# A change to a kernel

A Trainium2 kernel in Tile for eight cores. Each change is traced through the code before it is run; then its result is given, and at the end why.

## The reference

~~~python
import math
import jax, jax.numpy as jnp
from jax import lax
import numpy as np
D_MODEL = 2048
BATCH = 1
SEQ = 256
DEPTH = 1
CHUNK = 64
EPS = 1e-6
ATTN_WIDTH = D_MODEL // 2
HEAD_DIM = 64
N_Q_HEADS = ATTN_WIDTH // HEAD_DIM
N_KV_HEADS = max(1, N_Q_HEADS // 8)
Q_PER_KV = N_Q_HEADS // N_KV_HEADS
WINDOW = 128
WINDOW_CHUNKS = max(1, WINDOW // CHUNK)
KEY_BLOCK = WINDOW_CHUNKS * CHUNK
RET_WIDTH = D_MODEL - ATTN_WIDTH
RET_HEAD_DIM = 256
N_RET_HEADS = RET_WIDTH // RET_HEAD_DIM
D_FF = 4 * D_MODEL
KV_WIDTH = N_KV_HEADS * HEAD_DIM
IN_COLS = ATTN_WIDTH + 2 * KV_WIDTH + 4 * RET_WIDTH
N_MOD = 6
kernel_name = "hybrid_swa_sink_retention_block"
def _alibi_slopes(n_heads):
    return np.array([2.0 ** (-8.0 * (h + 1) / n_heads) for h in range(n_heads)], dtype=np.float32)
def _retention_log_gammas(n_heads):
    return np.log(1.0 - 2.0 ** (-5.0 - np.arange(n_heads, dtype=np.float64))).astype(np.float32)
def rmsnorm(x, g):
    xf = x.astype(jnp.float32)
    y = xf * lax.rsqrt(jnp.mean(xf * xf, axis=-1, keepdims=True) + EPS)
    return (y * g.astype(jnp.float32)).astype(x.dtype)
def modulate(h, shift, scale):
    return h * (1.0 + scale[:, None, :]) + shift[:, None, :]
def _band(t, n_chunks):
    parts = []
    for w in range(WINDOW_CHUNKS - 1, -1, -1):
        shifted = jnp.pad(t, ((0, 0), (w, 0), (0, 0), (0, 0), (0, 0)))[:, :n_chunks]
        parts.append(shifted)
    return jnp.concatenate(parts, axis=2)
def sliding_window_attention(q, k, v, sinks):
    b, t = q.shape[0], q.shape[1]
    n_chunks = t // CHUNK
    qc = q.reshape(b, n_chunks, CHUNK, N_KV_HEADS, Q_PER_KV, HEAD_DIM)
    kb = _band(k.reshape(b, n_chunks, CHUNK, N_KV_HEADS, HEAD_DIM), n_chunks)
    vb = _band(v.reshape(b, n_chunks, CHUNK, N_KV_HEADS, HEAD_DIM), n_chunks)
    scores = jnp.einsum('bcqhgd,bckhd->bchgqk', qc, kb).astype(jnp.float32) * (HEAD_DIM ** -0.5)
    q_pos = (WINDOW_CHUNKS - 1) * CHUNK + np.arange(CHUNK)
    k_pos = np.arange(KEY_BLOCK)
    dist = jnp.asarray(np.abs(q_pos[:, None] - k_pos[None, :]).astype(np.float32))
    slopes = jnp.asarray(_alibi_slopes(N_Q_HEADS)).reshape(N_KV_HEADS, Q_PER_KV)
    scores = scores - slopes[:, :, None, None] * dist
    key_chunk = jnp.arange(n_chunks)[:, None] - (WINDOW_CHUNKS - 1) + jnp.asarray(k_pos // CHUNK)[None, :]
    valid = (key_chunk >= 0)[None, :, None, None, None, :]
    scores = jnp.where(valid, scores, jnp.float32(-1e30))
    s = sinks.astype(jnp.float32).reshape(N_KV_HEADS, Q_PER_KV)[None, None, :, :, None, None]
    m = jnp.maximum(jnp.max(scores, axis=-1, keepdims=True), s)
    p = jnp.exp(scores - m)
    probs = p / (jnp.sum(p, axis=-1, keepdims=True) + jnp.exp(s - m))
    out = jnp.einsum('bchgqk,bckhd->bcqhgd', probs.astype(v.dtype), vb)
    return out.reshape(b, t, N_Q_HEADS * HEAD_DIM)
def retention(q, k, v):
    b, t = q.shape[0], q.shape[1]
    n_chunks = t // CHUNK
    f32 = jnp.float32
    def to_chunks(a):
        return a.astype(f32).reshape(b, n_chunks, CHUNK, N_RET_HEADS, RET_HEAD_DIM).transpose(1, 0, 3, 2, 4)
    qc, kc, vc = to_chunks(q), to_chunks(k) * (RET_HEAD_DIM ** -0.5), to_chunks(v)
    log_g = jnp.asarray(_retention_log_gammas(N_RET_HEADS))
    idx = jnp.arange(CHUNK, dtype=f32)
    intra_decay = jnp.exp(log_g[:, None, None] * jnp.abs(idx[:, None] - idx[None, :]))
    cross_decay = jnp.exp(log_g[:, None] * (idx + 1.0))
    state_decay = jnp.exp(log_g[:, None] * (CHUNK - 1.0 - idx))
    chunk_decay = jnp.exp(log_g * CHUNK)
    def step(state, xs):
        qi, ki, vi = xs
        a = jnp.einsum('bhqd,bhkd->bhqk', qi, ki) * intra_decay[None]
        o = jnp.einsum('bhqk,bhkv->bhqv', a, vi)
        o = o + jnp.einsum('bhqd,bhdv->bhqv', qi, state) * cross_decay[None, :, :, None]
        state = state * chunk_decay[None, :, None, None] + jnp.einsum(
            'bhkd,bhkv->bhdv', ki * state_decay[None, :, :, None], vi)
        return state, o
    s0 = jnp.zeros((b, N_RET_HEADS, RET_HEAD_DIM, RET_HEAD_DIM), f32)
    _, outs = lax.scan(step, s0, (qc, kc, vc))
    return outs.transpose(1, 0, 3, 2, 4).reshape(b, t, N_RET_HEADS, RET_HEAD_DIM)
def head_group_norm(y, g):
    mu = jnp.mean(y, axis=-1, keepdims=True)
    var = jnp.mean(jnp.square(y - mu), axis=-1, keepdims=True)
    yn = (y - mu) * lax.rsqrt(var + EPS)
    return yn.reshape(y.shape[0], y.shape[1], -1) * g.astype(jnp.float32)
def setup_float32(seed: int = 0) -> dict:
    key = jax.random.key(0)
    ks = jax.random.split(key, 16)
    f32 = jnp.float32
    nrm = lambda k, shape, s: jax.random.normal(k, shape, f32) * s
    return {
        "x": nrm(ks[0], (BATCH, SEQ, D_MODEL), 1.0),
        "c": nrm(ks[1], (BATCH, D_MODEL), 1.0),
        "w_ada": nrm(ks[2], (DEPTH, D_MODEL, N_MOD * D_MODEL), 0.5 * D_MODEL ** -0.5),
        "b_ada": nrm(ks[3], (DEPTH, N_MOD * D_MODEL), 0.01),
        "g_mix": 1.0 + nrm(ks[4], (DEPTH, D_MODEL), 0.02),
        "w_in": nrm(ks[5], (DEPTH, D_MODEL, IN_COLS), D_MODEL ** -0.5),
        "beta_attn": 1.0 + nrm(ks[6], (DEPTH, ATTN_WIDTH), 0.02),
        "sinks": nrm(ks[7], (DEPTH, N_Q_HEADS), 1.0),
        "g_ret": 1.0 + nrm(ks[8], (DEPTH, RET_WIDTH), 0.02),
        "w_out": nrm(ks[9], (DEPTH, D_MODEL, D_MODEL), D_MODEL ** -0.5),
        "g_ffn": 1.0 + nrm(ks[10], (DEPTH, D_MODEL), 0.02),
        "w1": nrm(ks[11], (DEPTH, D_MODEL, D_FF), D_MODEL ** -0.5),
        "w2": nrm(ks[12], (DEPTH, D_FF, D_MODEL), D_FF ** -0.5),
        "g_final": 1.0 + nrm(ks[13], (D_MODEL,), 0.02),
    }
def reference_float32(x, c, w_ada, b_ada, g_mix, w_in, beta_attn, sinks, g_ret, w_out, g_ffn, w1, w2, g_final):
    b, t, _ = x.shape
    for layer in range(DEPTH):
        mod = c @ w_ada[layer] + b_ada[layer]
        sh1, sc1, gt1, sh2, sc2, gt2 = jnp.split(mod, N_MOD, axis=-1)
        h = modulate(rmsnorm(x, g_mix[layer]), sh1, sc1)
        proj = h @ w_in[layer]
        cuts = np.cumsum([ATTN_WIDTH, KV_WIDTH, KV_WIDTH, RET_WIDTH, RET_WIDTH, RET_WIDTH])
        qa, ka, va, qr, kr, vr, gr = jnp.split(proj, cuts, axis=-1)
        ya = sliding_window_attention(
            qa.reshape(b, t, N_Q_HEADS, HEAD_DIM),
            ka.reshape(b, t, N_KV_HEADS, HEAD_DIM),
            va.reshape(b, t, N_KV_HEADS, HEAD_DIM),
            sinks[layer]) * beta_attn[layer]
        yr = retention(qr.reshape(b, t, N_RET_HEADS, RET_HEAD_DIM),
                       kr.reshape(b, t, N_RET_HEADS, RET_HEAD_DIM),
                       vr.reshape(b, t, N_RET_HEADS, RET_HEAD_DIM))
        yr = (jax.nn.silu(gr.astype(jnp.float32)) * head_group_norm(yr, g_ret[layer])).astype(x.dtype)
        y = jnp.concatenate([ya.astype(x.dtype), yr], axis=-1) @ w_out[layer]
        x = x + gt1[:, None, :] * y
        h2 = modulate(rmsnorm(x, g_ffn[layer]), sh2, sc2)
        f = jnp.square(jax.nn.relu(h2 @ w1[layer])) @ w2[layer]
        x = x + gt2[:, None, :] * f
    return rmsnorm(x, g_final)
_drawn_inputs = setup_float32
def setup_float32(seed=0):
    import zlib
    import numpy as np
    out = dict(_drawn_inputs(seed))
    spreads = {}
    factors = {'b_ada': 2.878,
     'g_mix': 5.408,
     'beta_attn': 25.723,
     'sinks': 8.0,
     'g_ret': 38.336,
     'g_ffn': 18.901,
     'g_final': 7.88}
    for name, (base, spread) in spreads.items():
        noise = np.random.default_rng([zlib.crc32(name.encode()), seed]).standard_normal(out[name].shape)
        drawn = base * np.exp(spread * noise) if base else spread * noise
        out[name] = __import__('jax').numpy.asarray(drawn.astype(out[name].dtype))
    for name, factor in factors.items():
        out[name] = (out[name] * factor).astype(out[name].dtype)
    return out
def setup_inputs():
    return {k: jnp.asarray(v).astype(jnp.bfloat16) for k, v in setup_float32(0).items()}
def reference(**inputs):
    out = reference_float32(**{k: v.astype(jnp.float32) for k, v in inputs.items()})
    return jax.tree.map(lambda v: v.astype(jnp.bfloat16), out)
~~~

## The kernel

This version passes the check below. Parts that the changes do not touch are left out, as marked.

~~~python
import numpy as np
import ml_dtypes
import concourse.bass as bass
from concourse import mybir
from concourse.kernels.custom_comms.operand import DstId, remote_transfer
from concourse.libnrt import PhysicalAddress
from concourse.replica_groups import get_dma_mask_from_physical, logical_to_physical_core_id
BF = mybir.dt.bfloat16
F32 = mybir.dt.float32
ALU = mybir.AluOpType
ACTF = mybir.ActivationFunctionType
AX = mybir.AxisListType
CORES = ("core_a", "core_b", "hbm")
EPS = 1e-6
def input_shard_spec():
    return {
        "w_out": (None, None, CORES),
        "w1": (None, None, CORES),
        "w2": (None, CORES, None),
        "g_ffn": (None, CORES),
        "g_final": (CORES,),
    }
def _slopes():
    slopes = np.array([2.0 ** (-8.0 * (h + 1) / 16) for h in range(16)], dtype=np.float32)
    return -np.repeat(slopes.reshape(8, 2), 64, axis=1).reshape(8, 128, 1)
def _decay():
    log_g = np.log(1.0 - 2.0 ** (-5.0 - np.arange(4, dtype=np.float64))).astype(np.float32)
    k = np.arange(256)[:, None]
    q = np.arange(256)[None, :]
    out = np.zeros((8, 128, 2, 128), np.float32)
    for r in range(8):
        h, p = r // 2, r % 2
        m = np.exp(log_g[h].astype(np.float64) * np.abs(q - k)) * (k // 64 <= q // 64) / 16.0
        m = m[:, 128 * p:128 * p + 128]
        out[r] = m.reshape(2, 128, 128).transpose(1, 0, 2)
    return out.astype(ml_dtypes.bfloat16)
def kernel(tc, ins, outs):
# ... lines 38 to 43 left out
    with tc.sbuf_pool(name="sb", bufs=1) as sb, tc.psum_pool(name="ps", bufs=7) as ps, tc.manual_schedule():
        def T(shape, dt, name):
            return sb.tile(shape, dt, name=name)
        def bank(dt=F32):
            return ps.tile([128, 512 if dt == F32 else 1024], dt, name="bank", tag="bank")
        def peer(arm, rank):
            phys = logical_to_physical_core_id(arm.logical - arm.logical % 8 + rank, arm.node_id_4)
            return PhysicalAddress.from_phys(phys, node_id=arm.node_id_4), get_dma_mask_from_physical(int(arm) % 128, phys)
        def arms():
            for arm in tc.SwitchCoreId([mybir.EngineType.Pool], n=256):
                yield arm, arm.logical % 8
        scratch = ps.tile([128, 512], F32, name="scratch", tag="scratch", bufs=1)
        V, S, G, P = nc.vector, nc.scalar, nc.gpsimd, nc.tensor
# ... lines 57 to 59 left out
        def rsqrt(dst, src, scale):
            S.activation(dst, src, ACTF.Ln, bias=epsc[0:dst.shape[0], :], scale=scale)
            S.activation(dst, dst, ACTF.Exp, scale=-0.5)
        busy = T([128, 512], BF, "busy")
        V.memset(busy[:], 0.0)
        def warm(n, cols=512):
            for _ in range(n):
                P.matmul(scratch[:, 0:cols], busy[:, 0:128], busy[:, 0:cols], start=True, stop=True)
        modr = T([128, 8, 2, 2], F32, "modr")
        d1 = T([128, 12, 128], BF, "d1")
        d2 = T([128, 3, 256], F32, "d2")
        ya = T([128, 8, 256], BF, "ya")
        yr = T([128, 8, 2, 128], BF, "yr")
        uu = T([128, 8, 2, 258], BF, "uu")
        ssr = T([8, 2, 256], BF, "ssr")
        fr0 = [T([128, 8, 128], BF, f"fr0{h}") for h in range(2)]
        fr1a = T([128, 8, 128], BF, "fr1a")
        fr1c = T([128, 8, 64], BF, "fr1c")
        fr1b = T([128, 8, 64], BF, "fr1b")
        gall = T([128, 8, 64], F32, "gall")
        fin = [T([128, 8, 132], F32, f"fin{t}") for t in range(2)]
        xs = T([128, 2, 2048], BF, "xs")
        ad1 = sb.tile([128, 16, 2, 256], BF, name="ad1", tag="tA")
        wi = sb.tile([128, 3, 16, 256], BF, name="wi", tag="tB")
        wo = T([128, 16, 256], BF, "wo")
        ad2a = sb.tile([128, 2, 16, 256], BF, name="ad2a", tag="tC")
        ad2b = T([128, 2, 16, 256], BF, "ad2b")
        w1 = T([128, 16, 1024], BF, "w1s")
        with tc.collective(
            replica_groups=[list(range(8))],
            shared_outs=[t[:] for t in (modr, d1, d2, ya, yr, uu, ssr, fr0[0], fr0[1], fr1a, fr1c, fr1b, gall, fin[0], fin[1])],
            sems=18,
        ) as cc:
            sems = list(cc.sems)
            queue = []
            def hold(name, *insts):
                for i_ in insts:
                    tc.add_manual_dep(named[name], i_.ins.name, mybir.DependencyInfo(mybir.DependencyClass.Sync, mybir.DependencyReason.DATA))
            named = {}
            def load(name, dst, src, depth=4):
                ins = nc.sync.dma_start(out=dst, in_=src).ins
                if len(queue) >= depth:
                    tc.add_manual_dep(ins, queue[-depth].name, mybir.DependencyInfo(mybir.DependencyClass.Sync, mybir.DependencyReason.DATA))
                if name not in ("gretb", "decay", "xo"):
                    queue.append(ins)
                named[name] = ins
            for t in range(2):
                load(f"x{t}", xs[:, t, :], x[0, 128 * t:128 * t + 128, :])
            allp = nc.partition_id()
            pid = apid = gpid = allp
            par, hd, ghd = pid % 2, pid // 2, pid // 2
            wa = w_ada[0].rearrange("(k p) (m c) -> p k m c", p=128, m=6)
            for v in (1, 0):
                for kk in range(4):
                    load(f"ad1{v}{kk}", ad1[:, 4 * kk:4 * kk + 4, v, :], wa[:, 4 * kk:4 * kk + 4, v, bass.ds(pid * 256, 256)])
            wv = w_in[0].rearrange("(k p) c -> p k c", p=128)
            offs = [1280 + par * 2048 + hd * 256, 2304 + par * 2048 + hd * 256, par * 1024 + hd * (1 - par) * 256]
            def load_wi(b):
                for kk in range(4):
                    load(f"wi{b}{kk}", wi[:, b, 4 * kk:4 * kk + 4, :], wv[:, 4 * kk:4 * kk + 4, bass.ds(offs[b], 256)])
            alibi = T([128, 448], F32, "alibi")
            decay = T([128, 2, 128], BF, "decay")
# ... lines 122 to 129 left out
            for kk in range(4):
                load(f"wo{kk}", wo[:, 4 * kk:4 * kk + 4, :], wov[:, 4 * kk:4 * kk + 4, :])
            load("gretb", gretb[:], ins["g_ret"][0:1, bass.ds(hd * 256, 256)].broadcast_to([128, 256]))
            load("decay", decay[:], decay_d[:, :, :, :].rearrange("r p a b -> r p (a b)")[bass.ds(pid, 1)].rearrange("r p (a b) -> (r p) a b", a=2))
            def load_ada(i, a=0, b=4):
                m = (2, 4, 3, 5)[i]
                for kk in range(a, b):
                    load(f"ad2{i}{kk}", (ad2a, ad2b)[i // 2][:, i % 2, 4 * kk:4 * kk + 4, :], wa[:, 4 * kk:4 * kk + 4, m, bass.ds(pid * 256, 256)])
            for i in range(3):
                load_ada(i)
            w1v = ins["w1"][0].rearrange("(r j p) c -> p j r c", j=2, p=128)
            w1j = w1[:].rearrange("p (r j) c -> p j r c", j=2)
            for i in range(4):
                for kk in range(4):
                    j, h = kk // 2, kk % 2
                    load(f"w1{i}{kk}", w1j[:, j, 4 * h:4 * h + 4, 256 * i:256 * i + 256], w1v[:, j, 4 * h:4 * h + 4, 256 * i:256 * i + 256])
            rows = T([48, 128], BF, "rows")
            rows2 = T([16, 128], BF, "rows2")
            ident32 = T([128, 128], F32, "ident32")
# ... lines 149 to 154 left out
            for m in range(2):
                S.dma_start(out=rows[32 + 2 * m:34 + 2 * m, :], in_=bt[m, bass.ds(apid, 1), :].rearrange("r (j q) -> (r j) q", j=2))
            S.dma_start(out=rows[16:32, :], in_=ins["g_mix"][0].rearrange("(k p) -> k p", p=128))
            gfinb = T([128, 256], BF, "gfinb")
            sink = T([128, 1], BF, "sink")
            bias5 = T([128, 256], BF, "bias5")
            G.memset(bias5[:], 0.0)
            G.dma_start(out=bias5[0:1, :], in_=ins["b_ada"][0:1, bass.ds(gpid * 256 + 5 * 2048, 256)])
            for i, m in enumerate((2, 4, 3)):
                G.dma_start(out=rows2[2 * i:2 * i + 2, :], in_=bt[m, bass.ds(gpid, 1), :].rearrange("r (j q) -> (r j) q", j=2))
            G.tensor_copy(xo[:, 0, :], xs[:, 0, bass.ds(gpid * 256, 256)])
            G.dma_start(out=rows2[8:10, :], in_=ins["g_ffn"][0].rearrange("(j q) -> j q", j=2))
            G.dma_start(out=rows2[10:11, :], in_=ins["beta_attn"][0:1, bass.ds(gpid * 128, 128)])
            for s in range(2):
                G.dma_start(out=sink[64 * s:64 * s + 64, :], in_=ins["sinks"][0:1, bass.ds(gpid * 2 + s, 1)].broadcast_to([64, 1]))
            G.tensor_copy(xo[:, 1, :], xs[:, 1, bass.ds(gpid * 256, 256)])
            G.dma_start(out=nsl[:], in_=slope_d[:, :, :][bass.ds(gpid, 1)].rearrange("r p a -> (r p) a"))
            for s in range(2):
                for c0, n, base, step in ((0, 1, 0, 64), (64, 2, 64, -64), (192, 2, 0, 64), (320, 2, 64, -64)):
                    G.iota(alibi[64 * s:64 * s + 64, c0:c0 + 64 * n], [[step, n], [-1, 64]], base=base, channel_multiplier=1, allow_small_or_imprecise_dtypes=True)
            ss = T([128, 4], F32, "ss")
            rs1 = T([128, 2], F32, "rs1")
# ... lines 177 to 180 left out
            def squares(t):
                jv = jvs[t]
                S.activation(jv[:, 0:1280], xs[:, t, 0:1280], ACTF.Square, accum_out=ss[:, 2 * t:2 * t + 1])
                V.scalar_tensor_tensor(jv[:, 1280:2048], xs[:, t, 1280:2048], 1.0, xs[:, t, 1280:2048], ALU.mult, ALU.mult, accum_out=ss[:, 2 * t + 1:2 * t + 2])
            def invrms(t):
                V.tensor_tensor(ss[:, 2 * t:2 * t + 1], ss[:, 2 * t:2 * t + 1], ss[:, 2 * t + 1:2 * t + 2], ALU.add)
                rsqrt(rs1[:, t:t + 1], ss[:, 2 * t:2 * t + 1], 1.0 / 2048)
            def flip(t, k0=0, k1=16):
                for k in range(k0, k1):
                    P.transpose(xt[k // 4][:, (k % 4) * 256 + 128 * t:(k % 4) * 256 + 128 * t + 128], xn[:, t, 128 * k:128 * k + 128], ident[:])
# ... lines 191 to 193 left out
            V.tensor_copy(ident32[:], ident[:])
            V.tensor_scalar(xn[:, 0, :], xs[:, 0, :], rs1[:, 0:1], None, ALU.mult)
            rt = bank(BF)
            P.transpose(rt[:, 0:48], rows[:], ident[0:48, 0:48])
# ... lines 198 to 208 left out
            def gemv(dst, w, k0, k1, first, last):
                for k in range(k0, k1):
                    for j in range(2):
                        last_ = P.matmul(dst[:, j:j + 1], w[:, k, 128 * j:128 * j + 128], colc[:, k:k + 1], start=(first and k == k0 and j == 0), stop=(last and k == k1 - 1), skip_group_check=True)
                return last_
            mp = bank()
            def mod1(v, kk):
                return gemv(mp[:, 2 * v:2 * v + 2], ad1[:, :, v, :], 4 * kk, 4 * kk + 4, v == 1 and kk == 0, kk == 3)
# ... lines 217 to 229 left out
            inc = cc.remote_dma_broadcast_einops(modr[:].rearrange("p r v j -> p r (v j)"), modc[:], remote_sem=sems[0], repeat="R p f -> S p R f")
            cc.wait_inc(sems[0], inc, acquire=[modr[:]])
            gsc = T([128, 8, 2], F32, "gsc")
            V.scalar_tensor_tensor(gsc[:], modr[:, :, 1, :], 1.0, colc[:, 16:32].rearrange("p (r j) -> p r j", j=2), ALU.add, ALU.mult)
# ... lines 234 to 241 left out
            s1 = sb.tile([128, 8, 128], BF, name="s1", tag="tE")
            s2 = sb.tile([128, 2, 256], F32, name="s2", tag="tD")
            def pair_send(sem, make):
                for arm, me in arms():
                    out_ = []
                    for e in range(2):
                        pa, mask = peer(arm, me - me % 2 + e)
                        dst, src = make(me % 2, e)
                        out_.append(remote_transfer(dst_ids=[DstId(rid=pa.rid, pnc=pa.pnc)], dma_engine_mask=mask & (0xFF if e == 0 else 0xFF00), remote_sem=sem.sem, src=src, dst=dst))
                    cc.remote_dma_fused(out_)
            def project(pj, b, k0, k1):
                for k in korder[k0:k1]:
                    for m in range(2):
                        last_ = P.matmul(pj[m][:, 0:256], wi[:, b, k, 128 * m:128 * m + 128], ht[:, k, :], start=(k == 0), stop=(k == 15))
                return last_
            def evac(pj, b):
                for d, eng in ((0, V.tensor_copy), (1, S.copy)):
                    eng(s1[:, 4 * b:4 * b + 4, :].rearrange("p (t d) f -> p t d f", d=2)[:, :, d], pj[d][:, 0:256].rearrange("p (t f) -> p t f", t=2))
# ... lines 260 to 267 left out
            pair_send(sems[1], lambda q, e: (d1[:, 8:12, :], s1[:, 0:4, :]) if q else (d1[:, 0:2, :], s1[:, 2 * e:2 * e + 2, :]))
            cc.wait_inc(sems[2], 16, acquire=[d2[:]])
            kp = bank()
            P.matmul(kp[:, 0:256], pick[:], d2[:, 1, :], start=True, stop=True)
# ... lines 272 to 295 left out
            project(pj1, 1, 4, 12)
            cc.wait_inc(sems[1], 16, acquire=[d1[:, 0:2, :], d1[:, 8:12, :]])
            vt = bank(BF)
            for t in range(2):
# ... lines 300 to 318 left out
            V.tensor_copy(col2[:], rt2[:, 0:16])
            V.tensor_tensor(rsum[:], rsum[:], es[:], ALU.add)
            V.reciprocal(rsum[:], rsum[:])
            warm(2)
            pt = bank(BF)
            for c, (o, n) in enumerate(segs):
                V.tensor_scalar(pr[:, o:o + n], pr[:, o:o + n], rsum[:, c:c + 1], None, ALU.mult)
            for c, (o, n) in enumerate(segs):
                P.transpose(pt[0:n, 128 * c:128 * c + 128], pr[:, o:o + n], ident[:])
# ... lines 328 to 331 left out
            def mod2(i):
                gemv(ap[:, 2 * i:2 * i + 2], (ad2a, ad2b)[i // 2][:, i % 2], 0, 16, i == 0, True)
            mod2(0)
            cc.wait_inc(sems[13], 16, acquire=[d1[:, 2:8, :]])
            gt = bank(BF)
            for d in range(2):
# ... lines 338 to 343 left out
            for c in range(4):
                n = 64 if c == 0 else 128
                vi = (0, 0, 2, 1)[c]
                for a in range(2):
                    P.matmul(yp[64 * a:64 * a + 64, 64 * c:64 * c + 64], vas[0:n, vi, :], pts[0:n, c, 64 * a:64 * a + 64], start=True, stop=True)
            thg = sb.tile([128, 2, 256], F32, name="thg", tag="tF")
            th, gate = thg[:, 0, :], thg[:, 1, :]
# ... lines 351 to 353 left out
            V.tensor_scalar(th, gx, -87.0, None, ALU.max)
            V.tensor_tensor(sm[:], st[:, 0:256].rearrange("p (a b) -> p a b", a=2), decay[:], ALU.mult)
            S.activation(th, th, ACTF.Exp, scale=-1.0)
            S.activation(yas[:], yp[:, 0:256], ACTF.Copy, scale=col2[:, 10:11])
            inc_a = cc.remote_dma_broadcast_einops(ya[:], yas[:], remote_sem=sems[4], repeat="R p f -> S p R f")
            S.activation(th, th, ACTF.Ln, bias=1.0)
            S.activation(th, th, ACTF.Exp, scale=-1.0)
            op = bank()
            for t in range(2):
                P.matmul(op[:, 0:256], sm[:, t, :], vv[:, t, :], start=(t == 0), stop=(t == 1))
            V.tensor_tensor(gate, gx, gretb[:], ALU.mult)
            bn = T([128, 6], F32, "bn")
            mv = T([128, 2], F32, "mv")
            rr = T([128, 1], F32, "rr")
            b_ = V.bn_stats(bn[:], op[:, 0:256])
            hold("ad222", b_)
            V.bn_aggr(mv[:], bn[:])
            rsqrt(rr[:], mv[:, 1:2], 1.0)
            V.scalar_tensor_tensor(gate, op[:, 0:256], mv[:, 0:1], gate, ALU.subtract, ALU.mult)
            yro = T([128, 256], BF, "yro")
            V.scalar_tensor_tensor(yro[:], gate, rr[:], th, ALU.mult, ALU.mult)
            warm(5)
            yt = bank(BF)
            for d in range(2):
                P.transpose(yt[:, 128 * d:128 * d + 128], yro[:, 128 * d:128 * d + 128], ident[:])
            yrs = T([128, 2, 128], BF, "yrs")
            hold("ad223", S.copy(yrs[:].rearrange("p a b -> p (a b)"), yt[:, 0:256]))
            inc = cc.remote_dma_broadcast_einops(yr[:], yrs[:], remote_sem=sems[3], repeat="R p d f -> S p R d f")
            mod2(1)
            xtp = bank(BF)
            for j in range(2):
                for t in range(2):
                    P.transpose(xtp[:, 256 * j + 128 * t:256 * j + 128 * t + 128], xo[:, t, 128 * j:128 * j + 128], ident[:])
            S.preload_act_table_set("abs_reciprocal_sqrt_and_small")
            xto = T([128, 2, 256], BF, "xto")
            S.copy(xto[:].rearrange("p a b -> p (a b)"), xtp[:, 0:512])
            wp = [bank(), bank()]
            cc.wait_inc(sems[4], inc_a, acquire=[ya[:]])
            for j in range(2):
                for k in range(8):
                    P.matmul(wp[j][:, 0:256], wo[:, k, 128 * j:128 * j + 128], ya[:, k, :], start=(k == 0), stop=False, skip_group_check=True)
            mod = T([128, 6], F32, "mod")
            V.tensor_tensor(mod[:, 0:4], ap[:, 0:4], col2[:, 0:4], ALU.add)
            a2 = T([128, 2], F32, "a2")
            V.scalar_tensor_tensor(a2[:], mod[:, 2:4], 1.0, col2[:, 8:10], ALU.add, ALU.mult)
            ma = T([128, 2], F32, "ma")
            V.tensor_tensor(ma[:], mod[:, 0:2], a2[:], ALU.mult)
            xa = T([128, 2, 256], F32, "xa")
            for j in range(2):
                V.tensor_scalar(xa[:, j, :], xto[:, j, :], a2[:, j:j + 1], None, ALU.mult)
            sh2 = T([128, 2, 1], BF, "sh2")
            us = T([128, 2, 256], BF, "us")
            x2 = sb.tile([128, 2, 256], F32, name="x2", tag="tD")
            sq = T([128, 2, 256], BF, "sq")
            cc.wait_inc(sems[3], inc, acquire=[yr[:]])
            incs = []
            for j in range(2):
                if j:
                    mod2(2)
                    V.tensor_tensor(sh2[:].rearrange("p j o -> p (j o)"), ap[:, 4:6], col2[:, 4:6], ALU.add)
                    inc_s = cc.remote_dma_broadcast_einops(uu[:, :, :, 256:257], sh2[:], remote_sem=sems[14], repeat="R p j f -> S p R j f")
                for n in range(8):
                    h, d = n // 2, n % 2
                    P.matmul(wp[j][:, 0:256], wo[:, 8 + n, 128 * j:128 * j + 128], yr[:, 2 * h:2 * h + 2, d, :], start=False, stop=(n == 7), skip_group_check=True)
                u_ = V.scalar_tensor_tensor(us[:, j, 0:256], wp[j][:, 0:256], ma[:, j:j + 1], xa[:, j, :], ALU.mult, ALU.add)
                V.scalar_tensor_tensor(x2[:, j, :], wp[j][:, 0:256], mod[:, j:j + 1], xto[:, j, :], ALU.mult, ALU.add)
                S.activation(sq[:, j, :], x2[:, j, :], ACTF.Square)
                hold(f"w10{2 + j}", u_)
                incs.append(cc.remote_dma_broadcast_einops(uu[:, :, j, 0:256], us[:, j, :], remote_sem=sems[5 + j], repeat="R p f -> S p R f"))
            sp2 = bank()
            x2p = bank()
            def squares(j):
                for t in range(2):
                    P.transpose(x2p[:, 256 * t + 128 * j:256 * t + 128 * j + 128], x2[:, j, 128 * t:128 * t + 128], ident32[:])
                P.matmul(sp2[0:1, 0:256], onesb[:, 0:1], sq[:, j, :], start=(j == 0), stop=(j == 1))
            squares(0)
            w2t = [sb.tile([128, 4, 2048], BF, name=f"w2{i}", tag=("tA", "tC")[i]) for i in range(2)]
            w2v = ins["w2"][0].rearrange("(k p) c -> p k c", p=128)
            for k in range(8):
                if k == 2:
                    load_ada(3, 0, 2)
                for kk in range(2):
                    load(f"w2{k}{kk}", w2t[k // 4][:, k % 4, 1024 * kk:1024 * kk + 1024], w2v[:, k, 1024 * kk:1024 * kk + 1024])
            load_ada(3, 2, 4)
            nc.sync.dma_start(out=gfinb[:], in_=ins["g_final"][:].rearrange("(o f) -> o f", o=1).broadcast_to([128, 256]))
            late = sb.tile([128, 12288], BF, name="late", tag="tB")
            rb = T([128, 256], F32, "rb")
            ft = late[:, 8192:10240].rearrange("p (m f) -> p m f", m=8)
            cc.wait_inc(sems[14], inc_s, acquire=[uu[:, :, :, 256:257]])
            cc.wait_inc(sems[5], incs[0], acquire=[uu[:, :, 0, 0:256]])
            hps = {}
            fo = T([128, 2, 132], F32, "fo")
            G.memset(fo[:], 0.0)
            def up(m, j, r0=0, r1=8):
                if j == 0 and r0 == 0:
                    hps[m] = bank()
                n = 257
                for r in range(r0, r1):
                    P.matmul(hps[m][:, 0:n], w1[:, 2 * r + j, 128 * m:128 * m + 128], uu[:, r, j, 0:n], start=(j == 0 and r == 0), stop=(j == 1 and r == 7), skip_group_check=True)
            def act(m):
                hp = hps[m]
                z = sb.tile([128, 256], F32, name="z", bufs=2)
                rl = sb.tile([128, 256], BF, name="rl", bufs=2)
                bb = sb.tile([128, 1], F32, name="bb", bufs=2)
                S.copy(bb[:], hp[:, 256:257])
                V.tensor_tensor(z[:], hp[:, 0:256], rb[:], ALU.mult)
                S.activation(rl[:], z[:], ACTF.Relu, bias=bb[:])
                V.tensor_tensor(ft[:, m, :], rl[:], rl[:], ALU.mult)
            up(0, 0)
            up(1, 0)
            squares(1)
            ssl = T([1, 2, 256], BF, "ssl")
            V.tensor_copy(ssl[:, 0, :], sp2[0:1, 0:256])
            V.tensor_tensor(ssl[:, 1, :], sp2[0:1, 0:256], ssl[:, 0, :], ALU.subtract)
            inc = cc.remote_dma_broadcast_einops(ssr[:].rearrange("r a f -> r (a f)"), ssl[:].rearrange("r a f -> r (a f)"), remote_sem=sems[7], repeat="R p f -> S (R p) f")
            x2t = sb.tile([128, 2, 256], F32, name="x2t", tag="tE")
            S.copy(x2t[:].rearrange("p a b -> p (a b)"), x2p[:])
            cc.wait_inc(sems[6], incs[1], acquire=[uu[:, :, 1, 0:256]])
            for h in range(2):
                up(0, 1, 4 * h, 4 * h + 4)
                up(1, 1, 4 * h, 4 * h + 4)
            for m in range(2, 8, 2):
                up(m, 0)
                up(m + 1, 0)
                if m == 2:
                    cc.wait_inc(sems[7], inc, acquire=[ssr[:]])
                    rp = bank()
                    for a in range(2):
                        P.matmul(rp[:, 0:256], onesb[0:8, :], ssr[:, a, :], start=(a == 0), stop=(a == 1))
                    S.activation(rb[:], rp[:, 0:256], ACTF.Abs_reciprocal_sqrt, bias=epsc[:], scale=1.0 / 2048)
                    act(0)
                    act(1)
                up(m, 1)
                act(m)
                up(m + 1, 1)
                act(m + 1)
            fs0 = [late[:, 1024 * h:1024 * h + 1024].rearrange("p (s f) -> p s f", s=8) for h in range(2)]
            fs1a = late[:, 2048:3072].rearrange("p (s f) -> p s f", s=8)
# ... lines 492 to 494 left out
            dp = {}
            def down(t, g, k0=0, k1=8):
                if k0 == 0:
                    dp[t, g] = bank()
                for k in range(k0, k1):
                    P.matmul(dp[t, g][:], ft[:, k, 128 * t:128 * t + 128], w2c[k // 4][:, k % 4, g], start=(k == 0), stop=(k == 7))
            def take(t, g, eng, s0=0, s1_=8):
                dst = fs0[g // 2][:, :, 64 * (g % 2):64 * (g % 2) + 64] if t == 0 else fs1a[:, :, 64 * g:64 * g + 64] if g < 2 else (fs1c, fs1b)[g - 2]
                eng(dst[:, s0:s1_], dp[t, g][:].rearrange("p (s f) -> p s f", s=8)[:, s0:s1_])
            def swap(dst, src, sem):
                i_ = cc.remote_dma_broadcast_einops(dst[:], src, remote_sem=sem, rearrange="R p S f -> S p R f")
                cc.wait_inc(sem, i_, acquire=[dst[:]])
            gacc = sb.tile([128, 2, 256], F32, name="gacc", tag="tF")
            g2h = T([128, 256], BF, "g2h")
            for k in range(8):
                V.scalar_tensor_tensor(gacc[:, k % 2, :], ad2b[:, 1, k, :], colf[:, k:k + 1], bias5[:] if k == 0 else busy[:, 0:256] if k == 1 else gacc[:, k % 2, :], ALU.mult, ALU.add)
            V.tensor_tensor(g2h[:], gacc[:, 0, :], gacc[:, 1, :], ALU.add)
            for u in ((0, 0), (0, 1), (0, 2), (0, 3), (1, 0)):
                dp[u] = bank()
            for k in range(8):
                if k == 7:
                    down(1, 1, 0, 1)
                for g in range(4):
                    P.matmul(dp[0, g][:], ft[:, k, 0:128], w2c[k // 4][:, k % 4, g], start=(k == 0), stop=(k == 7))
                P.matmul(dp[1, 0][:], ft[:, k, 128:256], w2c[k // 4][:, k % 4, 0], start=(k == 0), stop=(k == 7))
            for g in range(4):
                take(0, g, V.tensor_copy if g % 2 else S.copy)
                if g % 2:
                    swap(fr0[g // 2], fs0[g // 2], sems[8 if g == 1 else 16])
            fob = fo[:].bitcast(BF)
            jk2 = T([128, 256], BF, "jk2")
            gt2b = T([128, 256], F32, "gt2b")
            fsum = late[:, 10240:12288].bitcast(F32).rearrange("p (r f) -> p r f", r=4)
            def close(*parts):
                pgs = [sb.tile([128, 128], F32, name="pg", bufs=3) for _ in parts]
                for pg, (src, t, c0, c1, acc) in zip(pgs, parts):
                    V.tensor_tensor(pg[:, 0:c1 - c0], src, gt2b[:, c0:c1], ALU.mult)
                for pg, (src, t, c0, c1, acc) in zip(pgs, parts):
                    V.tensor_tensor(x2t[:, t, c0:c1], pg[:, 0:c1 - c0], x2t[:, t, c0:c1], ALU.add)
                    S.activation(jk2[:, 0:c1 - c0], x2t[:, t, c0:c1], ACTF.Square, accum_out=acc)
                for pg, (src, t, c0, c1, acc) in zip(pgs, parts):
                    V.tensor_tensor(fob[:, t, c0:c1], x2t[:, t, c0:c1], gfinb[:, c0:c1], ALU.mult)
            def fold(fr_, base=None):
                fp = bank()
                n = fr_.shape[2]
                if base is not None:
                    P.matmul(fp[:, 0:n], ident32[:], base, start=True, stop=False)
                for r in range(8):
                    P.matmul(fp[:, 0:n], ident[:], fr_[:, r, :], start=(r == 0 and base is None), stop=(r == 7))
                return fp[:, 0:n]
            def gather(t, w0, w1_, sem):
                return cc.remote_dma_broadcast_einops(fin[t][:, :, w0:w1_], fo[:, t, w0:w1_], remote_sem=sem, repeat="R p f -> S p R f")
            take(1, 0, S.copy)
            down(1, 1, 1, 4)
            gcol = bank()
            gemv(gcol[:, 0:2], ad2b[:, 1], 8, 16, True, True)
            g2c = T([128, 2], BF, "g2c")
            V.tensor_copy(g2c[:], gcol[:, 0:2])
            down(1, 1, 4, 8)
            gbp = bank()
            P.matmul(gbp[:, 0:256], onesb[:], g2h[:], start=True, stop=False, skip_group_check=True)
            for j in range(2):
                P.matmul(gbp[:, 128 * j:128 * j + 128], g2c[:, j:j + 1].broadcast_to([128, 128]), ident[:], start=False, stop=True, skip_group_check=True)
            take(1, 1, S.copy)
            S.copy(gt2b[:], gbp[:, 0:256])
            swap(fr1a, fs1a, sems[9])
            lastc = slice(192, 256)
            inc_a = cc.remote_dma_broadcast_einops(gall[:], gt2b[:, lastc], remote_sem=sems[17], repeat="R p f -> S p R f")
            halves = [slice(0, 128), slice(128, 256)]
            pgs = [sb.tile([128, 128], F32, name="pg", bufs=3) for _ in range(2)]
            def step(h, n):
                f_, c_ = fsum[:, :, halves[h]], halves[h]
                if n == 0:
                    V.tensor_tensor(f_, fr0[h][:, 0:4, :], fr0[h][:, 4:8, :], ALU.add)
                elif n == 1:
                    V.tensor_tensor(f_[:, 0:2], f_[:, 0:2], f_[:, 2:4], ALU.add)
                elif n == 2:
                    V.tensor_tensor(f_[:, 0], f_[:, 0], f_[:, 1], ALU.add)
                elif n == 3:
                    V.tensor_tensor(pgs[h][:], f_[:, 0], gt2b[:, c_], ALU.mult)
                elif n == 4:
                    V.tensor_tensor(x2t[:, 0, c_], pgs[h][:], x2t[:, 0, c_], ALU.add)
                elif n == 5:
                    V.tensor_tensor(fob[:, 0, c_], x2t[:, 0, c_], gfinb[:, c_], ALU.mult)
            def square(h):
                S.activation(jk2[:, halves[h]], x2t[:, 0, halves[h]], ACTF.Square, accum_out=fo[:, 0, 128 + h:129 + h])
# ... lines 581 to 584 left out
            fs_ = fsum[:, :, 0:128]
            V.tensor_tensor(fs_, fr1a[:, 0:4, :], fr1a[:, 4:8, :], ALU.add)
            V.tensor_tensor(fs_[:, 0:2], fs_[:, 0:2], fs_[:, 2:4], ALU.add)
            down(1, 2)
            take(1, 2, S.copy)
            swap(fr1c, fs1c, sems[15])
            square(0)
            square(1)
            inc_f[0] += gather(0, 64, 132, sems[11])
            cc.wait_inc(sems[17], inc_a, acquire=[gall[:]])
            dph = [bank(), bank()]
            def last(u, s0, s1_):
                n = 64 * (s1_ - s0)
                for k in range(8):
                    P.matmul(dph[u][:, 0:n], ft[:, k, 128:256], w2c[k // 4][:, k % 4, 3, s0:s1_], start=(k == 0), stop=(k == 7))
                V.tensor_tensor(fs1b[:, s0:s1_], dph[u][:, 0:n].rearrange("p (s f) -> p s f", f=64), gall[:, s0:s1_], ALU.mult)
            last(0, 0, 6)
            last(1, 6, 8)
# ... lines 603 to 606 left out
            def total(t):
                cc.wait_inc(sems[11 + t], inc_f[t], acquire=[fin[t][:]])
                if t:
                    V.tensor_reduce(tot[:, t:t + 1], fin[t][:, :, 128:132], AX.XY, ALU.add)
                else:
                    S.activation(junk[:].rearrange("p (r f) -> p r f", r=8), fin[t][:, :, 128:132], ACTF.Copy, accum_out=tot[:, t:t + 1])
                S.activation(tot[:, t:t + 1], tot[:, t:t + 1], ACTF.Abs_reciprocal_sqrt, bias=epsc[:], scale=1.0 / 2048)
            def scale(t, chunks, store):
                finb = fin[t][:].bitcast(BF)
                for r0, r1, eng in chunks:
                    o_ = ob[:, t, 256 * r0:256 * r1].rearrange("p (r f) -> p r f", f=256)
                    i_ = finb[:, r0:r1, 0:256]
                    if eng is S:
                        S.activation(o_, i_, ACTF.Copy, scale=tot[:, t:t + 1])
                    else:
                        eng.tensor_scalar(o_, i_, tot[:, t:t + 1], None, ALU.mult)
                for r0, r1, eng in store:
                    eng.dma_start(out=out[0, 128 * t:128 * t + 128, 256 * r0:256 * r1], in_=ob[:, t, 256 * r0:256 * r1])
# ... lines 625 to 639 left out
~~~

## The check

Each version is built for the chip and then run in the instruction-level simulator with its race detector on. The run must end, and the outputs must be finite and agree with the reference within bounds. A version can fail by a data race, a semaphore race, a deadlock, NaN or inf, wrong values, a read of memory that it has not written, or a refusal by the build. The simulator fills memory that was never written with NaN and refuses most reads of bytes that still belong to an earlier tile. Tile gives a tile its slot at its first write; tiles of one tag take their slots in the order in which the code first writes them, while other ready work may be reordered; a deadlock over slots is found when the kernel is built.

## Change 1, to the kernel above

~~~diff
--- before.py
+++ after.py
@@ -71,7 +71,7 @@
         ya = T([128, 8, 256], BF, "ya")
         yr = T([128, 8, 2, 128], BF, "yr")
         uu = T([128, 8, 2, 258], BF, "uu")
-        ssr = T([8, 2, 256], BF, "ssr")
+        ssr = T([16, 256], BF, "ssr")
         fr0 = [T([128, 8, 128], BF, f"fr0{h}") for h in range(2)]
         fr1a = T([128, 8, 128], BF, "fr1a")
         fr1c = T([128, 8, 64], BF, "fr1c")
@@ -88,7 +88,7 @@
         with tc.collective(
             replica_groups=[list(range(8))],
             shared_outs=[t[:] for t in (modr, d1, d2, ya, yr, uu, ssr, fr0[0], fr0[1], fr1a, fr1c, fr1b, gall, fin[0], fin[1])],
-            sems=18,
+            sems=20,
         ) as cc:
             sems = list(cc.sems)
             queue = []
@@ -136,7 +136,9 @@
                 for kk in range(a, b):
                     load(f"ad2{i}{kk}", (ad2a, ad2b)[i // 2][:, i % 2, 4 * kk:4 * kk + 4, :], wa[:, 4 * kk:4 * kk + 4, m, bass.ds(pid * 256, 256)])
             for i in range(3):
-                load_ada(i)
+                load_ada(i, 0, 3 if i == 2 else 4)
+            for q in range(2):
+                load(f"ad22{3 + q}", ad2b[:, 0, 12 + 2 * q:14 + 2 * q, :], wa[:, 12 + 2 * q:14 + 2 * q, 3, bass.ds(pid * 256, 256)])
             w1v = ins["w1"][0].rearrange("(r j p) c -> p j r c", j=2, p=128)
             w1j = w1[:].rearrange("p (r j) c -> p j r c", j=2)
             for i in range(4):
@@ -377,7 +379,7 @@
             for d in range(2):
                 P.transpose(yt[:, 128 * d:128 * d + 128], yro[:, 128 * d:128 * d + 128], ident[:])
             yrs = T([128, 2, 128], BF, "yrs")
-            hold("ad223", S.copy(yrs[:].rearrange("p a b -> p (a b)"), yt[:, 0:256]))
+            hold("ad224", S.copy(yrs[:].rearrange("p a b -> p (a b)"), yt[:, 0:256]))
             inc = cc.remote_dma_broadcast_einops(yr[:], yrs[:], remote_sem=sems[3], repeat="R p d f -> S p R d f")
             mod2(1)
             xtp = bank(BF)
@@ -387,11 +389,12 @@
             S.preload_act_table_set("abs_reciprocal_sqrt_and_small")
             xto = T([128, 2, 256], BF, "xto")
             S.copy(xto[:].rearrange("p a b -> p (a b)"), xtp[:, 0:512])
-            wp = [bank(), bank()]
+            wp = [[bank(), bank()] for _ in range(2)]
             cc.wait_inc(sems[4], inc_a, acquire=[ya[:]])
             for j in range(2):
                 for k in range(8):
-                    P.matmul(wp[j][:, 0:256], wo[:, k, 128 * j:128 * j + 128], ya[:, k, :], start=(k == 0), stop=False, skip_group_check=True)
+                    for t in range(2):
+                        P.matmul(wp[j][t][:, 0:128], wo[:, k, 128 * j:128 * j + 128], ya[:, k, 128 * t:128 * t + 128], start=(k == 0), stop=False, skip_group_check=True)
             mod = T([128, 6], F32, "mod")
             V.tensor_tensor(mod[:, 0:4], ap[:, 0:4], col2[:, 0:4], ALU.add)
             a2 = T([128, 2], F32, "a2")
@@ -412,14 +415,19 @@
                     mod2(2)
                     V.tensor_tensor(sh2[:].rearrange("p j o -> p (j o)"), ap[:, 4:6], col2[:, 4:6], ALU.add)
                     inc_s = cc.remote_dma_broadcast_einops(uu[:, :, :, 256:257], sh2[:], remote_sem=sems[14], repeat="R p j f -> S p R j f")
-                for n in range(8):
-                    h, d = n // 2, n % 2
-                    P.matmul(wp[j][:, 0:256], wo[:, 8 + n, 128 * j:128 * j + 128], yr[:, 2 * h:2 * h + 2, d, :], start=False, stop=(n == 7), skip_group_check=True)
-                u_ = V.scalar_tensor_tensor(us[:, j, 0:256], wp[j][:, 0:256], ma[:, j:j + 1], xa[:, j, :], ALU.mult, ALU.add)
-                V.scalar_tensor_tensor(x2[:, j, :], wp[j][:, 0:256], mod[:, j:j + 1], xto[:, j, :], ALU.mult, ALU.add)
+                for t in range(2):
+                    c_ = slice(128 * t, 128 * t + 128)
+                    for n in range(8):
+                        h, d = n // 2, n % 2
+                        P.matmul(wp[j][t][:, 0:128], wo[:, 8 + n, 128 * j:128 * j + 128], yr[:, 2 * h + t, d, :], start=False, stop=(n == 7), skip_group_check=True)
+                    u_ = V.scalar_tensor_tensor(us[:, j, c_], wp[j][t][:, 0:128], ma[:, j:j + 1], xa[:, j, c_], ALU.mult, ALU.add)
+                    if t != j:
+                        hold(f"w10{2 + j}", u_)
+                    incs.append(cc.remote_dma_broadcast_einops(uu[:, :, j, c_], us[:, j, c_], remote_sem=sems[(5, 18, 6, 19)[2 * j + t]], repeat="R p f -> S p R f"))
+                for t in range(2):
+                    c_ = slice(128 * t, 128 * t + 128)
+                    V.scalar_tensor_tensor(x2[:, j, c_], wp[j][t][:, 0:128], mod[:, j:j + 1], xto[:, j, c_], ALU.mult, ALU.add)
                 S.activation(sq[:, j, :], x2[:, j, :], ACTF.Square)
-                hold(f"w10{2 + j}", u_)
-                incs.append(cc.remote_dma_broadcast_einops(uu[:, :, j, 0:256], us[:, j, :], remote_sem=sems[5 + j], repeat="R p f -> S p R f"))
             sp2 = bank()
             x2p = bank()
             def squares(j):
@@ -439,17 +447,15 @@
             late = sb.tile([128, 12288], BF, name="late", tag="tB")
             rb = T([128, 256], F32, "rb")
             ft = late[:, 8192:10240].rearrange("p (m f) -> p m f", m=8)
-            cc.wait_inc(sems[14], inc_s, acquire=[uu[:, :, :, 256:257]])
-            cc.wait_inc(sems[5], incs[0], acquire=[uu[:, :, 0, 0:256]])
+            cc.wait_inc(sems[5], incs[0], acquire=[uu[:, :, 0, 0:128]])
             hps = {}
             fo = T([128, 2, 132], F32, "fo")
             G.memset(fo[:], 0.0)
-            def up(m, j, r0=0, r1=8):
-                if j == 0 and r0 == 0:
+            def up(m, j, r0=0, r1=8, c0=0, c1=257):
+                if j == 0 and r0 == 0 and c0 == 0:
                     hps[m] = bank()
-                n = 257
                 for r in range(r0, r1):
-                    P.matmul(hps[m][:, 0:n], w1[:, 2 * r + j, 128 * m:128 * m + 128], uu[:, r, j, 0:n], start=(j == 0 and r == 0), stop=(j == 1 and r == 7), skip_group_check=True)
+                    P.matmul(hps[m][:, c0:c1], w1[:, 2 * r + j, 128 * m:128 * m + 128], uu[:, r, j, c0:c1], start=(j == 0 and r == 0 and c0 == 0), stop=(j == 1 and r == 7), skip_group_check=True)
             def act(m):
                 hp = hps[m]
                 z = sb.tile([128, 256], F32, name="z", bufs=2)
@@ -459,27 +465,36 @@
                 V.tensor_tensor(z[:], hp[:, 0:256], rb[:], ALU.mult)
                 S.activation(rl[:], z[:], ACTF.Relu, bias=bb[:])
                 V.tensor_tensor(ft[:, m, :], rl[:], rl[:], ALU.mult)
-            up(0, 0)
-            up(1, 0)
+            up(0, 0, c1=128)
+            up(1, 0, c1=128)
+            cc.wait_inc(sems[18], incs[1], acquire=[uu[:, :, 0, 128:256]])
+            cc.wait_inc(sems[14], inc_s, acquire=[uu[:, :, :, 256:257]])
+            up(0, 0, c0=128)
+            up(1, 0, c0=128)
             squares(1)
             ssl = T([1, 2, 256], BF, "ssl")
             V.tensor_copy(ssl[:, 0, :], sp2[0:1, 0:256])
             V.tensor_tensor(ssl[:, 1, :], sp2[0:1, 0:256], ssl[:, 0, :], ALU.subtract)
-            inc = cc.remote_dma_broadcast_einops(ssr[:].rearrange("r a f -> r (a f)"), ssl[:].rearrange("r a f -> r (a f)"), remote_sem=sems[7], repeat="R p f -> S (R p) f")
+            inc = 0
+            for a in range(2):
+                inc += cc.remote_dma_broadcast_einops(ssr[8 * a:8 * a + 8, :], ssl[:, a, :], remote_sem=sems[7], repeat="R p f -> S (R p) f")
             x2t = sb.tile([128, 2, 256], F32, name="x2t", tag="tE")
             S.copy(x2t[:].rearrange("p a b -> p (a b)"), x2p[:])
-            cc.wait_inc(sems[6], incs[1], acquire=[uu[:, :, 1, 0:256]])
-            for h in range(2):
-                up(0, 1, 4 * h, 4 * h + 4)
-                up(1, 1, 4 * h, 4 * h + 4)
+            cc.wait_inc(sems[6], incs[2], acquire=[uu[:, :, 1, 0:128]])
+            up(0, 1, 0, 4, c1=128)
+            up(1, 1, 0, 4, c1=128)
+            cc.wait_inc(sems[19], incs[3], acquire=[uu[:, :, 1, 128:256]])
+            up(0, 1, 0, 4, c0=128)
+            up(1, 1, 0, 4, c0=128)
+            up(0, 1, 4, 8)
+            up(1, 1, 4, 8)
             for m in range(2, 8, 2):
                 up(m, 0)
                 up(m + 1, 0)
                 if m == 2:
                     cc.wait_inc(sems[7], inc, acquire=[ssr[:]])
                     rp = bank()
-                    for a in range(2):
-                        P.matmul(rp[:, 0:256], onesb[0:8, :], ssr[:, a, :], start=(a == 0), stop=(a == 1))
+                    P.matmul(rp[:, 0:256], onesb[0:16, :], ssr[:], start=True, stop=True)
                     S.activation(rb[:], rp[:, 0:256], ACTF.Abs_reciprocal_sqrt, bias=epsc[:], scale=1.0 / 2048)
                     act(0)
                     act(1)
@@ -512,8 +527,10 @@
             for u in ((0, 0), (0, 1), (0, 2), (0, 3), (1, 0)):
                 dp[u] = bank()
             for k in range(8):
-                if k == 7:
+                if k == 6:
                     down(1, 1, 0, 1)
+                elif k == 7:
+                    down(1, 1, 1, 4)
                 for g in range(4):
                     P.matmul(dp[0, g][:], ft[:, k, 0:128], w2c[k // 4][:, k % 4, g], start=(k == 0), stop=(k == 7))
                 P.matmul(dp[1, 0][:], ft[:, k, 128:256], w2c[k // 4][:, k % 4, 0], start=(k == 0), stop=(k == 7))
@@ -545,7 +562,6 @@
             def gather(t, w0, w1_, sem):
                 return cc.remote_dma_broadcast_einops(fin[t][:, :, w0:w1_], fo[:, t, w0:w1_], remote_sem=sem, repeat="R p f -> S p R f")
             take(1, 0, S.copy)
-            down(1, 1, 1, 4)
             gcol = bank()
             gemv(gcol[:, 0:2], ad2b[:, 1], 8, 16, True, True)
             g2c = T([128, 2], BF, "g2c")
~~~

### Trace

1. The diff, hunk by hunk.
 - `ssr` goes from `[8, 2, 256]` to `[16, 256]` BF.
 - `sems` goes from 18 to 20.
 - The `ad22` weight load becomes three loads of four k and two loads of two k.
 - `hold` on the `yrs` copy names `ad224`.
 - `wp` becomes 2×2 banks (tag `bank`), with ya matmuls of N=128.
 - yr matmuls, `us` and its broadcasts are split by token half `t`, on sems 5, 18, 6 and 19; the `x2` writes follow the sends.
 - `up` gains `c0, c1`, and the wait on `sems[14]` moves later.
 - `ssl` goes out as two broadcasts on `sems[7]`; `rp` becomes one matmul with K=16.
 - `down(1, 1, …)` pieces move to k=6 and k=7, and the later `down(1, 1, 1, 4)` goes.

2. Weight loads. `load_ada(2, 0, 3)` covers kk=0,1,2, so k 0..11 under `ad220..ad222`. The new loop gives `ad223` for k 12:14 and `ad224` for 14:16, both into `ad2b[:, 0]`. The old tuple `(2, 4, 3, 5)[2]` gives m=3, and the new source uses 3. All 16 k are written before `mod2(2)` reads them. `hold("ad222", b_)` still finds its name.

3. Can the holds form a cycle? `hold` makes the named load wait for a later compute instruction. `ad224` waits for the `yrs` copy, which follows `bn_stats`, the transposes and `mod2(0)`. `mod2(0)` reads `ad2a[:, 0]`, loaded ahead of `ad224`. `mod2(1)` comes after the copy and reads `ad2a[:, 1]`, also loaded earlier. `w102` now waits for `u_` at j=0, t=1, since `t != j`. That needs `wo`, `yr`, `ma` and `xa`, none from a w1 load. `w103` waits for j=1, t=0, behind `mod2(2)`, which needs `ad220..ad224`, all before w1. The first w1 reader is `up(0, 0, c1=128)`, later on PE. The edges run one way.

4. Bank demand around `wp`. The pool has seven. Of the banks whose later reads are printed, `ap` lives until `ap[:, 4:6]` is read; four `wp` make five; `x2p` and `sp2` make seven. Before that, `yt` ends at the `yrs` copy, `xtp` at the `xto` copy and `op` at `gate`, none of which needs `wp`. The definition of `ap` and some early tiles are in left-out lines, but no printed later read keeps another bank alive. The first `hps` needs a freed bank: `wp[0][0]` ends with its `x2` read on V, which depends only on earlier PE work. With `sp2, x2p, hps0..hps3, rp` the count is again seven, and `sp2` ends after both `ssl` writes. There is no circular wait.

5. Accumulation in `wp[j][t]`. At k=0 each of the four banks gets its own `start=True`; k=1..7 and the eight yr matmuls add, with `stop` at n=7. Could interleaving t=0 and t=1 clear bits? The Trainium skill's PSUM page says a first matmul clears only its own 2 KiB bank, and each group owns a bank. For n=5, t=1: h=2, d=1, `yr[:, 5, 1, :]`, which is the second half of the old `yr[:, 4:6, 1, :]`. The ya side reads columns 128:256. Token halves agree with `xa[:, j, c_]`.

6. `us`, `x2` and `sq`. Both halves of `us` are written before their sends, each send reading only its half. `x2` is fully written over two trips before `Square` and before the transposes. Each V instruction has one PSUM tensor (`wp`) and one SBUF tensor, which is legal.

7. Semaphores for `uu`. Index 2j+t into `(5, 18, 6, 19)` gives incs[0]→5, incs[1]→18, incs[2]→6, incs[3]→19. The waits are 5/incs[0], 18/incs[1], 6/incs[2] and 19/incs[3], matching acquired halves. New indices 18 and 19 exist with 20 semaphores and could not be used in unseen lines of the 18-semaphore version. All four `uu` sends and the `sh2` send stand before the first of these waits, so cores cannot block one another.

8. `up` with halves. `up(0, 0, c1=128)` allocates `hps[0]`, starts at r=0 and writes columns 0:128 from the half acquired by `sems[5]`. Then 18 and 14 are waited, and `up(0, 0, c0=128)` writes 128:257 without start. Does that add stale sums? The start cleared bits of the entire bank, so r=0 overwrites and r=1..7 add; that follows from the PSUM rule. The c0 call does not reallocate, because of `c0 == 0`. For j=1: r 0..3 first half after 6, second half after 19, then r 4..7 full width. Column 256 receives j=0 and j=1 for every r. `stop` falls at r=7. Each of `m=0,1` has its own bank, so the second start harms nothing.

9. `ssr`. Send a=0 targets partitions 0:8 from `ssl[:, 0, :]`, and a=1 targets 8:16; `(R p)` with R=8, p=1 fits. Could the wait on `sems[7]` pass with only one set landed? `inc` is the sum of both returns, so the wait needs every increment; the same form stands in `inc_f[0] += gather(…)`. `onesb[0:16, :]` is valid, because `onesb[:]` pairs with the 128-partition `g2h`. The one matmul sums hi and lo over eight cores, the same total as before. Per partition `ssr` shrinks from 1024 to 512 bytes.

10. `down`. At k=6, `down(1, 1, 0, 1)` allocates the sixth `dp` bank; at most `hps[6]` or `hps[7]` must free, through `act`, whose PE inputs were issued earlier. At k=7, k 1..3 follow, reading `ft[:, 1..3]` and `w2c[0]`, both already used by the loop. The later `down(1, 1, 4, 8)` finishes. The steps 0, 1..3, 4..7 give eight products with one start. `take(1, 1, …)` still follows.

11. Weighing. No fault was met. The riskiest new access is the bank half written by `up(…, c0=128)` with no start, closed by `start=(j == 0 and r == 0 and c0 == 0)` on the preceding half in the same bank. Next is the four-bank `wp`, closed by the count of seven over printed lifetimes. Left-out lines around `ap` leave a small doubt. The forecast is that the version passes.

Verdict before the run: it passes the check (chance of passing: 88 in 100).

### Result

The version passed the check.

## Why change 1 passed

A near version gave wrong values:

~~~text
AssertionError: relative error 2.749650e-01 > 2e-2
assert 0.27496500494374815 < 0.02
~~~

From that version to this one:

~~~diff
--- before.py
+++ after.py
@@ -390,9 +390,10 @@
             xto = T([128, 2, 256], BF, "xto")
             S.copy(xto[:].rearrange("p a b -> p (a b)"), xtp[:, 0:512])
-            wp = [bank(), bank()]
+            wp = [[bank(), bank()] for _ in range(2)]
             cc.wait_inc(sems[4], inc_a, acquire=[ya[:]])
             for j in range(2):
                 for k in range(8):
-                    P.matmul(wp[j][:, 0:256], wo[:, k, 128 * j:128 * j + 128], ya[:, k, :], start=(k == 0), stop=False, skip_group_check=True)
+                    for t in range(2):
+                        P.matmul(wp[j][t][:, 0:128], wo[:, k, 128 * j:128 * j + 128], ya[:, k, 128 * t:128 * t + 128], start=(k == 0), stop=False, skip_group_check=True)
             mod = T([128, 6], F32, "mod")
             V.tensor_tensor(mod[:, 0:4], ap[:, 0:4], col2[:, 0:4], ALU.add)
@@ -419,10 +420,12 @@
                     for n in range(8):
                         h, d = n // 2, n % 2
-                        P.matmul(wp[j][:, c_], wo[:, 8 + n, 128 * j:128 * j + 128], yr[:, 2 * h + t, d, :], start=False, stop=(n == 7), skip_group_check=True)
-                    u_ = V.scalar_tensor_tensor(us[:, j, c_], wp[j][:, c_], ma[:, j:j + 1], xa[:, j, c_], ALU.mult, ALU.add)
+                        P.matmul(wp[j][t][:, 0:128], wo[:, 8 + n, 128 * j:128 * j + 128], yr[:, 2 * h + t, d, :], start=False, stop=(n == 7), skip_group_check=True)
+                    u_ = V.scalar_tensor_tensor(us[:, j, c_], wp[j][t][:, 0:128], ma[:, j:j + 1], xa[:, j, c_], ALU.mult, ALU.add)
                     if t != j:
                         hold(f"w10{2 + j}", u_)
                     incs.append(cc.remote_dma_broadcast_einops(uu[:, :, j, c_], us[:, j, c_], remote_sem=sems[(5, 18, 6, 19)[2 * j + t]], repeat="R p f -> S p R f"))
-                V.scalar_tensor_tensor(x2[:, j, :], wp[j][:, 0:256], mod[:, j:j + 1], xto[:, j, :], ALU.mult, ALU.add)
+                for t in range(2):
+                    c_ = slice(128 * t, 128 * t + 128)
+                    V.scalar_tensor_tensor(x2[:, j, c_], wp[j][t][:, 0:128], mod[:, j:j + 1], xto[:, j, c_], ALU.mult, ALU.add)
                 S.activation(sq[:, j, :], x2[:, j, :], ACTF.Square)
             sp2 = bank()
@@ -453,5 +456,5 @@
                     hps[m] = bank()
                 for r in range(r0, r1):
-                    P.matmul(hps[m][:, c0:c1], w1[:, 2 * r + j, 128 * m:128 * m + 128], uu[:, r, j, c0:c1], start=(j == 0 and r == 0), stop=(j == 1 and r == 7), skip_group_check=True)
+                    P.matmul(hps[m][:, c0:c1], w1[:, 2 * r + j, 128 * m:128 * m + 128], uu[:, r, j, c0:c1], start=(j == 0 and r == 0 and c0 == 0), stop=(j == 1 and r == 7), skip_group_check=True)
             def act(m):
                 hp = hps[m]
~~~

The weakest place is the split of `up(0, …)` and `up(1, …)` into two column ranges of one PSUM bank. `up(0, 0, c1=128)` starts the bank at r=0 and sums r=0..7 into columns 0:128; then `up(0, 0, c0=128)` fills 128:257. The passing line has `start=(j == 0 and r == 0 and c0 == 0)`, so the second range clears nothing: its r=0 matmul finds clear bits and overwrites, and r=1..7 add.

The near version has `start=(j == 0 and r == 0)`, without `c0 == 0`. Its second range starts again and clears the bits of the whole bank. The first j=1 matmul on columns 0:128 then overwrites the j=0 sum, which drops 8 × 128 = 1024 of the 2048 contraction rows for m=0 and m=1; m=2..7 are not split. No error is raised at that point, which fits the finite `relative error 2.749650e-01 > 2e-2`. The rule is from the Trainium skill's PSUM page.

The other differing lines give `wp[j]` two banks. The near version's one-bank `wp` starts once at k=0 over 0:256 and only adds afterwards, so it likely did no harm; it was not run alone.

On a chip. No chip run of this version is shown, and a pass in the simulator leaves that open.

The trace in hindsight. Step 8 decided it: it asked whether the half without start adds stale sums and closed that with the single start per bank, the very clause that the near version lacks. Step 4 rested partly on left-out lines around `ap`, and step 11 kept that doubt; the pass settles that the bank demand builds and that the holds of step 3 form no cycle. Step 5's concern about interleaved groups is also settled by the run, though by the same rule one `wp` bank per j would do as well if, as in the near version, a single start at k=0 covers 0:256; a start for each token half in a shared bank would clear the other half's bits.

To carry over. When one PSUM bank's accumulation is split into column ranges that are open at once on the same quadrants, check that only the first matmul issued in that bank × quadrant has start set, since a second start there clears the bits of the earlier range and its next matmul overwrites.
